# A change to a kernel

A Trainium2 kernel in raw Bass. Each change is traced through the code before it is run; then its result is given, and at the end why.

## The inputs

From the reference program:

~~~python
D_MODEL = 1024
BATCH = 1
SEQ = 2048
DEPTH = 1
DEC_BATCH = 8
DEC_SEQ = 4
PAST_LEN = 2048
PAGE_SIZE = 128
C_CONV = 512
CONV_W = 31
N_HEADS = 8
N_KV_HEADS = 4
HEAD_DIM = 64
Q_PER_KV = N_HEADS // N_KV_HEADS
ATTN_W = N_HEADS * HEAD_DIM
N_IDX_HEADS = 8
IDX_DIM = 64
TOPK_MAX = 256
Q_BLOCK = 128
N_GROUPS = 4
EXP_PER_GROUP = 8
N_EXPERTS = N_GROUPS * EXP_PER_GROUP
EXPERT_TOP_K = 2
D_EXPERT = 256
MOE_BLOCK = 128
DN_ALPHA = (2 * DEPTH) ** 0.25
DN_BETA = (8 * DEPTH) ** -0.25
LN_EPS = 1e-5
SPLIT_SIZES = (C_CONV, C_CONV, N_HEADS * HEAD_DIM, N_KV_HEADS * HEAD_DIM, N_KV_HEADS * HEAD_DIM,
               N_IDX_HEADS * IDX_DIM, IDX_DIM, N_IDX_HEADS, 2 * D_MODEL)
N_IN = sum(SPLIT_SIZES)
SPLIT_POINTS = tuple(np.cumsum(SPLIT_SIZES)[:-1].tolist())
kernel_name = 'hybrid_conformer_dsa_hmoe_step'
~~~

The reference program's inputs, by name, type and shape:

~~~text
x_prompt: float32 [1, 2048, 1024]
x_sample: float32 [8, 4, 1024]
cache_k: float32 [1, 160, 128, 4, 64]
cache_v: float32 [1, 160, 128, 4, 64]
cache_kidx: float32 [1, 160, 128, 64]
state_conv: float32 [1, 8, 30, 512]
page_table: int32 [8, 16]
w_in: float32 [1, 1024, 4680]
b_in: float32 [1, 4680]
conv_w: float32 [1, 31, 512]
conv_b: float32 [1, 512]
conv_ln_g: float32 [1, 512]
conv_ln_b: float32 [1, 512]
w_conv_out: float32 [1, 512, 1024]
w_attn_out: float32 [1, 512, 1024]
w_out: float32 [1, 1024, 1024]
ln1_g: float32 [1, 1024]
ln1_b: float32 [1, 1024]
router_group_w: float32 [1, 1024, 4]
router_group_b: float32 [1, 4]
router_expert_w: float32 [1, 1024, 32]
router_expert_b: float32 [1, 32]
w_gate: float32 [1, 32, 1024, 256]
w_up: float32 [1, 32, 1024, 256]
w_down: float32 [1, 32, 256, 1024]
ln2_g: float32 [1, 1024]
ln2_b: float32 [1, 1024]
~~~

## The kernel

This version passes the check below. Parts that the changes do not touch are left out, as marked.

~~~python
from contextlib import ExitStack
import concourse.bass as bass
from concourse import mybir
F32 = mybir.dt.float32
I32 = mybir.dt.int32
ALU = mybir.AluOpType
ACT = mybir.ActivationFunctionType
AX = mybir.AxisListType
P = 128
D = 1024
KD = D // P
T = 2048
DB, DS = 8, 4
S = DB * DS
# ... lines 15 to 20 left out
NH, NKV, HD = 8, 4, 64
# ... lines 22 to 58 left out
    def sb(self, name, shape, dt=F32):
        return self.ctx.enter_context(self.nc.sbuf_tensor(self.tag + name, shape, dt))
# ... lines 61 to 126 left out
    for first, each, points, last in ((EARLY_AT, 2, ((0, 0), (0, 1), (1, 1)), NE_STEPS),
                                      (LATER_AT, 1, ((0, 0), (0, 1), (1, 0), (1, 1), (2, 0), (2, 1)), len(STEPS))):
# ... lines 129 to 166 left out
def front(nc, c, arena, early, edges, kT, kiT, later, wi_tok):
# ... lines 168 to 170 left out
    with Phase(nc, "p_") as ph:
# ... lines 172 to 231 left out
        turned, x_hi_done, x_kept, acc_full, acc_kept, w_hi_done, glu_done, conv_done = (
            ph.sem(n) for n in ("turned", "x_hi_done", "x_kept", "acc_full", "acc_kept", "w_hi_done", "glu_done", "conv_done"))
# ... lines 234 to 265 left out
        with ph.block() as block:
            @block.sync
            def _(sp):
                w_in = c.inp["w_in"][0].rearrange("(k p) n -> p k n", p=P)
                def weights(n):
# ... lines 271 to 410 left out
            def _(pe):
                def turn(half, j):
                    i = 2 * (8 * half + j)
                    n = rows_in(half, j)
                    pe.wait_ge(x_loaded[j], 16 * (half + 1 if j < 8 else 1))
                    if half and j == 0:
                        pe.wait_ge(scaled, 2)
                    for h in range(2):
                        if i + h >= 4:
                            pe.wait_ge(x_kept, i + h - 3)
                        for k in range(4):
                            f = (4 * h + k) * P
                            m = nc.tensor.transpose(turn_bank[(i + h) % 4][:, k * P:k * P + n], xt[0:n, j, f:f + P], c.ident[0:n, 0:n])
                        m.then_inc(turned, 1)
# ... lines 425 to 430 left out
                def product(n, tb, ks):
# ... lines 432 to 434 left out
                    if ks[0] == 0:
                        if n >= 2:
                            pe.wait_ge(acc_kept, chunks_before(n - 2) + min(tb, HALVES[BLOCKS[n - 2][1]][2] - 1) + 1)
                        if n in (0, NS):
                            pe.wait_ge(x_kept, 16 * half + 2 * min(-(-(tb + 1) * width // P), 8 + half))
                        if n == 1:
                            pe.wait_ge(vec_kept, 2)
                        if n in (NS, NS + 1) and tb == 2:
                            pe.wait_ge(x_kept, 2 * len(XT))
# ... lines 444 to 449 left out
                def history():
                    pe.wait_ge(h_loaded, 32)
                    pe.wait_ge(x_kept, 16)
# ... lines 453 to 474 left out
                def mean(q):
# ... lines 476 to 478 left out
                    if q == 0:
                        pe.wait_ge(x_kept, 16)
# ... lines 481 to 501 left out
                def early_weights(later):
                    if later:
                        pe.wait_ge(x_kept, 2 * len(XT))
# ... lines 505 to 568 left out
            def _(act):
                def turn(half, j):
                    i, n = 2 * (8 * half + j), rows_in(half, j)
                    for h in range(2):
                        act.wait_ge(turned, i + h + 1)
                        if half:
                            act.wait_ge(acc_full, chunks_before(NS - 1) + (1 if j < 4 else 2))
                        nc.scalar.copy(x_hi[:, 4 * h:4 * h + 4, j * P:j * P + n], turn_bank[(i + h) % 4].rearrange("p (k t) -> p k t", k=4)[:, :, 0:n]).then_inc(x_hi_done, 1)
# ... lines 577 to 595 left out
                def keep(t):
# ... lines 597 to 606 left out
                    nc.scalar.copy(ki_tok[0:n, t % 2, :], kw[0:n, 0:HD]).then_inc(t_kept, 1)
# ... lines 608 to 722 left out
            def _(dve):
                ch = Chain(dve, s_chain)
                def turn(half, j):
                    i, n = 2 * (8 * half + j), rows_in(half, j)
                    for h in range(2):
                        dve.wait_ge(x_hi_done, i + h + 1)
                        at = slice(j * P, j * P + n)
                        nc.vector.tensor_tensor(x_lo[:, 4 * h:4 * h + 4, at], turn_bank[(i + h) % 4].rearrange("p (k t) -> p k t", k=4)[:, :, 0:n],
                                                x_hi[:, 4 * h:4 * h + 4, at].bitcast(F32), ALU.subtract).then_inc(x_kept, 1)
                def tables():
# ... lines 733 to 947 left out
    def __init__(self, ph, n, rows=P):
        self.low, self.width, self.mid, self.count, self.step, self.high, self.top, self.need = (
            ph.sb(f"th_{x}", [rows, n]) for x in ("low", "width", "mid", "count", "step", "high", "top", "need"))
# ... lines 951 to 980 left out
PACE = [0, 0, 0, 8, 8, 8, 8, 8, 12, 12, 16, 14, 14, 12, 0, 0]
# ... lines 982 to 1003 left out
def background(g, i):
    t, part = g // 4, g % 4
    first, last = PACE[t] * part // 4, PACE[t] * (part + 1) // 4
# ... lines 1007 to 1020 left out
        turn, half = 0, 0
# ... lines 1022 to 1083 left out
def attend_prompt(nc, c, early, edges, kT, kiT, later, wi_tok):
    at = Counts()
    with Phase(nc, "q_") as ph:
# ... lines 1087 to 1107 left out
        step = ph.sb("step", [P, 2])
# ... lines 1109 to 1143 left out
        with ph.block() as block:
            @block.sync
            def _(sp):
                def load_qi(j):
                    last = len(cuts(seek_length(j - 2), 512)) - 1
                    sp.wait_ge(s_full[last % 2], at.dots[j - 2, 3, last][1])
                    sp.wait_ge(s_full[0], at.dots[j - 2, 3, last // 2 * 2][1])
# ... lines 1151 to 1155 left out
                for i, (first, last) in enumerate(V_CUTS):
                    sp.dma_start(v_tok[:, first:last, :], c.out["v_prompt"][0, 0, first * P:last * P].rearrange("(t p) h d -> p t (h d)", p=P)).then_inc(v_loaded[i], 16)
# ... lines 1158 to 1205 left out
                def turn(g, x):
                    t = g // 4
                    pe.wait_ge(exp_done, 2 * g + x + 1)
                    for a, b in cuts(blocks(t), 4):
                        n = at.turns[g, x, a // 4]
                        bank_free(n)
                        for k in range(a, b):
                            m = nc.tensor.transpose(ps_t[n % 3][:, (k - a) * P:(k - a + 1) * P], sm[:, g % 2, x, k * P:(k + 1) * P], c.ident[:])
                        m.then_inc(t_full, 1)
# ... lines 1215 to 1277 left out
            def _(act):
# ... lines 1279 to 1287 left out
                def keep_turned(g, x):
                    if g:
                        act.wait_ge(pv_done, 2 * g)
                    for a, b in cuts(blocks(g // 4), 4):
                        n = at.turns[g, x, a // 4]
                        act.wait_ge(t_full, n + 1)
                        nc.scalar.copy(pT[:, x, a:b, :], ps_t[n % 3][:, 0:(b - a) * P].rearrange("p (b q) -> p b q", q=P)).then_inc(t_kept, 1)
                def keep_raw(t):
# ... lines 1296 to 1298 left out
                    nc.scalar.copy(o_raw[:, t % 2], ps_o[:]).then_inc(o_kept, 1)
                def keep_out(t):
# ... lines 1301 to 1304 left out
                    nc.scalar.copy(oT_st[:, t % 2], ps_t[n % 3][:].rearrange("p (b q) -> p b q", q=P)).then_inc(t_kept, 1)
# ... lines 1306 to 1331 left out
                def keep_branch(i):
# ... lines 1333 to 1336 left out
                    nc.scalar.copy(conv_b[:, i % 2], ps_t[n % 3][:]).then_inc(t_kept, 1)
# ... lines 1338 to 1371 left out
            def _(dve):
# ... lines 1373 to 1483 left out
                for g in range(NSLOT):
                    t, nxt = g // 4, (g + 1) // 4
                    last, here = (dotted_in(g - 1) if g else None), dotted_in(g)
# ... lines 1487 to 1511 left out
            def _(pool):
# ... lines 1513 to 1559 left out
                for bp in range(2):
                    for x in range(2):
                        pool.indirect_dma_start(index_rows_of(c, bp)[:, x, :], None, c.inp["cache_kidx"][0].rearrange("n (a s) d -> (n a) (s d)", s=SLOTS),
                                                bass.IndirectOffsetOnAxis(ap=c.row_no[:, 2 * bp + x:2 * bp + x + 1], axis=0)).then_inc(c.kid_loaded[bp], 16)
# ... lines 1564 to 1578 left out
def gather_keys(pool, c, dst, u):
    g, t, b = key_unit(u)
    k_rows = c.inp["cache_k"][0].rearrange("n (a s) h d -> (n a) (s h d)", s=4)
    pool.indirect_dma_start(dst, None, k_rows, bass.IndirectOffsetOnAxis(ap=c.row4[:, t, b:b + 1], axis=0)).then_inc(c.k_loaded[u % KR], 16)
# ... lines 1583 to 1607 left out
NG, NE, EPG, F = 4, 32, 8, 256
NL = NG + NE
NTL = NT + 1
CT = 4
HB = P // CT
NHB = (2 * TT - NE) // HB + NE
NBLK = (NHB + CT - 1) // CT
# ... lines 1615 to 1659 left out
def prepare(nc, c, mem, y_s, room, branch_weights, first):
    with Phase(nc, "n_") as ph:
# ... lines 1662 to 1700 left out
        with ph.block() as block:
# ... lines 1702 to 1720 left out
            def _(pool):
                index_rows = c.inp["cache_kidx"][0].rearrange("n (a s) d -> (n a) (s d)", s=SLOTS)
                for bp in range(2, 4):
                    for x in range(2):
                        pool.indirect_dma_start(index_keys_of(bp)[:, x, :], None, index_rows,
                                                bass.IndirectOffsetOnAxis(ap=c.row_no[:, 2 * bp + x:2 * bp + x + 1], axis=0)).then_inc(c.kid_loaded[bp], 16)
# ... lines 1727 to 1745 left out
            def _(pe):
                def index_turn(k):
# ... lines 1748 to 1752 left out
                    for i in range(4):
                        at = (4 * m + i) * 2 * HD
                        last = nc.tensor.transpose(pI[k % 2][:, i * P:(i + 1) * P], index_keys_of(2 * g + b // 2)[:, b % 2, at:at + 2 * HD], c.ident[:])
                    last.then_inc(i_turned, 1)
# ... lines 1757 to 1792 left out
                def turn(u):
                    pe.wait_ge(k_loaded[u % KR], 16 * (u // KR + 1))
                    for gh in range(2):
                        e = 2 * u + gh
                        if e >= 5:
                            pe.wait_ge(kept[(e - 5) % 2], (e - 5) // 2 + 1)
                        elif e >= 3:
                            pe.wait_ge(i_kept[e - 3], 8)
                        for s in range(4):
                            k = s * 2 * P + gh * P
                            m = nc.tensor.transpose(ptk[e % 5][:, s * P:(s + 1) * P], kk[u % KR][:, k:k + P], c.ident[:])
                        m.then_inc(turned, 1)
# ... lines 1805 to 1849 left out
            def _(act):
                def index_keep(k):
                    g, b, m = index_place(k)
                    act.wait_ge(i_turned, k + 1)
                    nc.scalar.copy(index_turned(g)[:, b, m, :], pI[1][:]).then_inc(i_kept[1], 1)
# ... lines 1855 to 1861 left out
                def keep_sums(n):
                    act.wait_ge(sum_full, 4)
                    nc.scalar.copy(natural(n), pD[1][32 * n:32 * n + 32, :].rearrange("r (s p) -> r s p", s=4)).then_inc(sum_kept[1], 1)
                def keep(u):
# ... lines 1866 to 1871 left out
                    nc.scalar.copy(kT[:, j % 2, u % 4, 1, :], ptk[(2 * u + 1) % 5][:]).then_inc(kept[1], 1)
# ... lines 1873 to 1892 left out
            def _(dve):
# ... lines 1894 to 1917 left out
                def weights():
# ... lines 1919 to 1986 left out
def mix(nc, c, mem, y_s, room, wc, wa, branch_weights, first, logits, pk):
    NB = T // 512
    items = [ORDER[4 * b:4 * b + 4] if b < LAST_BLOCK else ORDER[4 * b:] for b in range(NB)]
    with Phase(nc, "x2_") as ph:
# ... lines 1991 to 2030 left out
        pX, pS = ph.ps("X", [P, 512]), ph.ps("S", [P, 512])
        o_weights, affine, made, x_loaded = (ph.sem(n) for n in ("o_weights", "affine", "made", "x_loaded"))
        x1_stored = [ph.sem(f"x1_stored{i}") for i in range(2)]
        ab_full, m_done, c_full, c_kept, var_ready, rstd_ready, x1_ready, x_full, x_kept, r_full, r_kept, s_chain = (
            ph.sem(n) for n in ("ab_full", "m_done", "c_full", "c_kept", "var_ready", "rstd_ready", "x1_ready", "x_full", "x_kept", "r_full", "r_kept",
# ... lines 2036 to 2059 left out
        with ph.block() as block:
            @block.sync
            def _(sp):
# ... lines 2063 to 2088 left out
                for b in range(NB):
                    for f in range(2, KD):
# ... lines 2091 to 2094 left out
                        if b == 0 and f == 3:
                            sp.dma_start(wo[:], w_out[:, NR:KD]).then_inc(o_weights, 16)
# ... lines 2097 to 2134 left out
            def _(pool):
                v_rows = c.inp["cache_v"][0].rearrange("n (a s) h d -> (n a) (s h d)", s=2)
                def values(k):
# ... lines 2138 to 2142 left out
                    for b in range(4):
                        pool.indirect_dma_start(vv[:, k % 2, b, :], None, v_rows,
                                                bass.IndirectOffsetOnAxis(ap=c.row8[:, i, 4 * g + b:4 * g + b + 1], axis=0)).then_inc(v_loaded[k % 2], 16)
# ... lines 2146 to 2161 left out
                nc.gpsimd.iota(pk.order[:], [[0, 1], [-1, NE]], base=NE, channel_multiplier=0, allow_small_or_imprecise_dtypes=True).then_inc(made, 1)
# ... lines 2163 to 2165 left out
                for b in range(NB):
                    for f in range(KD):
                        if b == 0 and f == NR:
# ... lines 2169 to 2171 left out
                            pool.dma_start(rb[:, NG:NL], c.inp["router_expert_b"].to_broadcast([P, NE])).then_inc(affine, 16)
# ... lines 2173 to 2193 left out
            def _(pe):
# ... lines 2195 to 2317 left out
                def turn(n, h):
                    r = rows_of(ORDER[n])
                    if h == 0:
                        pe.wait_ge(x1_ready, n + 1)
                        if n:
                            pe.wait_ge(r_kept, n)
                        if n == 8:
                            pe.wait_ge(mask_used, 7)
                    else:
                        pe.wait_ge(x_kept, 2 * n + (1 if turned_into(n, 1) is pX else 0))
                    for k in range(4):
                        m = nc.tensor.transpose(turned_into(n, h)[:, k * P:k * P + r], x1[0:r, n % 2, (4 * h + k) * P:(4 * h + k + 1) * P], c.ident[0:r, 0:r])
                    m.then_inc(x_full, 1)
                def route(n):
# ... lines 2332 to 2334 left out
                    pe.wait_ge(x_kept, 2 * n + 2)
# ... lines 2336 to 2373 left out
            def _(act):
                def sample(pos):
# ... lines 2376 to 2383 left out
                    if step_of(TURN_AT, (5, 5), pos):
# ... lines 2385 to 2388 left out
                        if t == 4:
                            nc.scalar.copy(pT[0:DS, SLOTS, :], pS[0:DS, 0:P]).then_inc(p_kept, 1)
                        else:
                            nc.scalar.copy(pT[:, 4 * t:4 * t + 4, :], pS[:].rearrange("p (s r) -> p s r", s=4)).then_inc(p_kept, 1)
                    if step_of(OT_AT, (1, 1), pos):
                        g = step_of(OT_AT, (1, 1), pos)[0]
                        act.wait_ge(so_turned, 2 * g + 2)
                        for x in range(2):
                            half = slice(x * HD, (x + 1) * HD)
                            src = pS[half, 0:P].rearrange("d (b k x q) -> d x k b q", b=4, k=CB, x=2)[:, x]
                            nc.scalar.copy(oT_s[half, :, 16 * g:16 * g + 16].rearrange("d k (b q) -> d k b q", b=4), src).then_inc(so_kept, 1)
                    if pos == GATES_AT:
                        act.wait_ge(gs_turned, 4)
                        nc.scalar.copy(gates_s, pB[0]).then_inc(gs_kept, 1)
                def round_weights(k):
                    if k == 0:
                        act.wait_ge(first.wo_loaded, 16)
                    nc.scalar.copy(wo_hi[:, k], wo_raw[:, k]).then_inc(wo_hi_done, 1)
                def round_up(b, f):
                    act.wait_ge(m_done, 8 * b + f + 1)
                    nc.scalar.copy(mT_hi[:, f], raw[:, f % 2]).then_inc(m_hi_done, 1)
                def keep(n, h):
# ... lines 2411 to 2414 left out
                    nc.scalar.copy(x1T[:, 4 * h:4 * h + 4, 0:r], turned_into(n, h).rearrange("p (k t) -> p k t", k=4)[:, :, 0:r]).then_inc(x_kept, 1)
# ... lines 2416 to 2438 left out
            def _(dve):
# ... lines 2440 to 2509 left out
                def logit(n):
# ... lines 2511 to 2513 left out
                    nc.vector.tensor_tensor(logits[0:r, t, :], pX[0:r, 0:NL], rb[0:r], ALU.add).then_inc(r_kept, 1)
# ... lines 2515 to 2591 left out
        self.oh = ph.sb("oh", [P, 2, NTL, NE], mybir.dt.bfloat16)
        self.tops = ph.sb("tops", [P, 2, NTL, 1])
        self.ex = ph.sb("ex", [P, NTL, NG])
# ... lines 2595 to 2619 left out
WS, WD, LAG, FIRST = 4, 5, 3, 2
# ... lines 2621 to 2625 left out
class Weights:
    def __init__(self, ph):
# ... lines 2628 to 2630 left out
        self.d_loaded = [ph.sem(f"d_loaded{a}") for a in range(WD)]
        self.rows = ph.sb("rows", [P, 2, D])
# ... lines 2633 to 2639 left out
def gather_pair(pool, c, w, place, t):
    n = min(P, TT - t * P)
    for a in range(2):
        pool.indirect_dma_start(pair_of(w, t)[0:n, a, :], None, c.yb, bass.IndirectOffsetOnAxis(ap=place[0:n, a, t:t + 1], axis=0)).then_inc(w.ye_loaded[t % YS], 16)
def gather_first_rows(pool, c, w, first_tok):
    pool.indirect_dma_start(w.rows[:, 0, :], None, c.x1, bass.IndirectOffsetOnAxis(ap=first_tok[:, 0:1], axis=0)).then_inc(w.x_loaded[0], 16)
def gather_quarters(pool, c, w, slot_quarter, j):
    quarters = c.x1.rearrange("t (r d) -> (t r) d", r=CT)
    for x in range(CT):
        pool.indirect_dma_start(w.rows[:, j % 2, x * QD:(x + 1) * QD], None, quarters,
                                bass.IndirectOffsetOnAxis(ap=slot_quarter[:, x, j:j + 1], axis=0)).then_inc(w.x_loaded[j % 2], 16)
def load_residual(q, c, last, t):
    n = min(P, TT - t * P)
    q.dma_start(last.z[t][0:n, :], c.x1[t * P:t * P + n, :]).then_inc(last.loaded[t], 16)
def load_gate_up(q, c, w, e, slot):
    for g, name in enumerate(("w_gate", "w_up")):
        src = c.inp[name][0].rearrange("e (p k) f -> p e (k f)", k=KD)
        q.dma_start(w.gu[:, bass.ds(slot, 1), g].rearrange("p a k f -> p a (k f)"), src[:, bass.ds(e, 1)]).then_inc(w.gu_loaded[slot], 16)
def load_down(q, c, w, e, slot):
    src = c.inp["w_down"][0].rearrange("e (k p) d -> p e k d", k=2)
    q.dma_start(w.d[:, bass.ds(slot, 1)], src[:, bass.ds(e, 1)]).then_inc(w.d_loaded[slot], 16)
def route(nc, c, logits, pk, gate, place, slots, tables, last, w):
    expert_of, groups_before = tables
    first_tok, slot_quarter = slots
    BF16 = mybir.dt.bfloat16
    with Phase(nc, "r_") as ph:
# ... lines 2666 to 2695 left out
        with ph.block() as block:
# ... lines 2697 to 2722 left out
            def _(act):
# ... lines 2724 to 2726 left out
                nc.scalar.activation(pk.ex[:], pk.ex[:], ACT.Exp).then_inc(e_done, 1)
                nc.scalar.activation(ratio[:], ratio[:], ACT.Exp).then_inc(e_done, 1)
            @block.tensor
            def _(pe):
# ... lines 2731 to 2734 left out
                nc.tensor.matmul(last_sum[:, 0:NE], ones[:], flat[:, 512:512 + NE], start=True, stop=True).then_inc(sums_full, 1)
                pe.wait_ge(below_made, 2)
                nc.tensor.matmul(last_rank[:, 0:NE], below[:], flat[:, 512:512 + NE], start=True, stop=True).then_inc(rank_full, 1)
                nc.tensor.matmul(first_rank[:], below[:], flat[:, 0:512], start=True, stop=False)
                for t in range(NT - 1):
                    m = nc.tensor.matmul(first_rank[:, (t + 1) * NE:NT * NE].rearrange("p (t e) -> p t e", e=NE), ones[:],
                                         both[:, t:t + 1, :].to_broadcast([P, NT - 1 - t, NE]), start=False, stop=(t == NT - 2))
# ... lines 2742 to 2754 left out
                for x in range(CT):
                    m = nc.tensor.matmul(pquarter[:, x * NBLK:(x + 1) * NBLK], pick_tile[:, x].rearrange("p r s -> p (r s)"), slotf, start=True, stop=True)
                m.then_inc(quarters_full, 1)
            @block.vector
            def _(dve):
                ch = Chain(dve, s_chain)
                for stage in range(3):
                    pick(ch, nc, logits, pk, wk, NT - 1, NT, stage)
                ch.link(nc.vector.tensor_tensor(both[:], pk.oh[:, 0], pk.oh[:, 1], ALU.add))
# ... lines 2764 to 2766 left out
                ch.link(nc.vector.tensor_tensor(ratio[:], pk.tops[:, 1], pk.tops[:, 0], ALU.subtract))
                dve.sem_inc(e_ready, 1)
                dve.wait_ge(sums_full, 2)
                ch.link(nc.vector.tensor_reduce(cnt, all_sum[:].rearrange("p (t e) -> p e t", e=NE), AX.X, ALU.add))
                ch.link(nc.vector.tensor_tensor(cnt, cnt, last_sum[:, 0:NE], ALU.add))
# ... lines 2772 to 2781 left out
                nc.vector.tensor_scalar(exc[:], exc[:], float(NE - 1), None, ALU.min).then_inc(exc_ready, 1)
# ... lines 2783 to 2787 left out
                ch.mark(nc.vector.tensor_copy(expert_of[:], pe_row[0:1, 0:2 * ROWB]))
                dve.wait_ge(rank_full, 2)
                first = start.rearrange("p (a e) -> p a e", a=1)
                ch.mark(nc.vector.tensor_tensor(rank[:, 0:NT], first_rank[:].rearrange("p (t e) -> p t e", e=NE), first.to_broadcast([P, NT, NE]), ALU.add))
                ch.link(nc.vector.tensor_tensor(rank[:, NT], last_rank[:, 0:NE], cnt, ALU.add))
                ch.link(nc.vector.tensor_tensor(rank[:, NT], rank[:, NT], last_sum[:, 0:NE], ALU.subtract))
                ch.link(nc.vector.tensor_tensor(rank[:, NT], rank[:, NT], start, ALU.add))
                for a in range(2):
                    ch.mark(nc.vector.tensor_tensor(el[:, a], pk.oh[:, a], rank[:], ALU.mult))
                ch.sync()
                ch.link(nc.vector.tensor_reduce(placef.rearrange("p a t -> p (a t)"), el[:].rearrange("p a t e -> p (a t) e"), AX.X, ALU.add))
                ch.link(nc.vector.tensor_copy(place[:], placef))
                ch.mark(nc.vector.tensor_scalar(cut[:, :, 0], place[:], P - 1, None, ALU.bitwise_and))
                ch.link(nc.vector.tensor_scalar(cut[:, :, 1], place[:], 7, None, ALU.logical_shift_right))
# ... lines 2802 to 2812 left out
                ch.link(nc.vector.tensor_reduce(gsum[:], pk.ex[:], AX.X, ALU.add))
                ch.link(nc.vector.tensor_scalar(ratio1[:], ratio[:], 1.0, None, ALU.add))
                ch.link(nc.vector.tensor_tensor(gsum[:], gsum[:], ratio1[:], ALU.mult))
                ch.link(nc.vector.reciprocal(gate[:, 0], gsum[:, :, 0]))
                ch.link(nc.vector.tensor_tensor(gate[:, 1], gate[:, 0], ratio[:, :, 0], ALU.mult))
                dve.wait_ge(slots_full, 1)
                nc.vector.tensor_scalar(first_tok[:], pslot[:, 0:1], float(MIDDLE), None, ALU.add).then_inc(slots_known, 1)
                nc.vector.tensor_copy(slotf, pslot[:, 0:NBLK]).then_inc(slots_kept, 1)
                dve.wait_ge(tiles_made, 2 * CT)
# ... lines 2822 to 2832 stand in the diff
        d_own = ph.sb("d_own", [P, 2, D])
        wide = 2 * KD * F
        hT = [c.shared[:, wide:wide + P], c.early[:, 4 * D:4 * D + P]]
        gu_of = [None] + [m.rearrange("p (g k f) -> p g k f", g=2, k=KD) for m in (c.shared[:, 0:wide], c.late[:, 0:wide], c.late[:, wide:2 * wide])]
        d_of = [None] + [c.early[:, i * 2 * D:(i + 1) * 2 * D].rearrange("p (k d) -> p k d", k=2) for i in range(2)] + [d_own]
        pX = [ph.ps(f"X{i}", [P, 512]) for i in range(2)]
        pG = [ph.ps(f"G{i}", [P, 512]) for i in range(2)]
        pH = [ph.ps(f"H{k}", [P, 512]) for k in range(2)]
        pY = ph.ps("Y", [P, 2, 512])
        x_turned, x_kept, gu_full, sg_done, h_done, h_turned, h_kept, y_full, seen, seen_pool, gu_landed, d_landed = (
            ph.sem(n) for n in ("x_turned", "x_kept", "gu_full", "sg_done", "h_done", "h_turned", "h_kept", "y_full", "seen", "seen_pool", "gu_landed", "d_landed"))
        y_kept = ph.sem("y_kept")
        gu_kept, d_kept = ([None] + [ph.sem(f"{n}{x}") for x in range(1, CT)] for n in ("gu_kept", "d_kept"))
        CH = KD // 2
        rounds = (NBLK - 3) // 2
        def tile_of(x):
            return slice(x * HB, (x + 1) * HB)
        def part(k):
            return slice(k * P, (k + 1) * P)
        with ph.block() as block:
            @block.sync
            def _(sp):
                def groups_of(e):
                    return sp.value_load(groups_before[0:1, e:e + 1], min_val=1, max_val=NBLK)
                def next_down(e):
                    sp.wait_ge(y_full, groups_of(e) * 2 * CT + 2 * CT)
                    load_down(sp, c, w, e + WD, e % WD)
# ... lines 2860 to 2863 left out
                for j in range(SURE, NBLK):
                    sp.dma_start(c.yb[j * P:j * P + P, :], c.x1[0:P, :]).then_inc(w.y_filled, 16)
                for e in range(NE - WS):
                    sp.wait_ge(gu_full, groups_of(e) * CT + CT)
                    load_gate_up(sp, c, w, e + WS, e % WS)
                    if e >= LAG:
                        next_down(e - LAG)
                for e in range(NE - WS - LAG, NE - WD):
                    next_down(e)
                for q in range(LAG):
# ... lines 2874 to 2880 stand in the diff
                for t in range(2 * LAG, NEXT):
                    load_residual(sp, c, last, t)
# ... lines 2883 to 2889 stand in the diff
                pool.wait_ge(w.y_stored[0], (live + 1) // 2 * 16 + 16)
                pool.wait_ge(w.y_stored[1], live // 2 * 16 + 16)
                pool.sem_inc(seen_pool, 1)
                for t in range(YEARLY):
                    if t % 2 == 0:
                        pool.wait_ge(gu_full, done[t // 2] * CT + CT)
                        pool.sem_inc(seen_pool, 1)
                    gather_pair(pool, c, w, place, t)
            @block.tensor
            def _(pe):
                pe.sem_inc(gu_full, CT)
                pe.sem_inc(y_full, 2 * CT)
                def turn_first():
                    pe.wait_ge(w.x_loaded[0], 16)
                    for h in range(2):
                        for k in range(4):
# ... lines 2906 to 2912 stand in the diff
                        if k == 0:
                            pe.wait_ge(gu_landed, j + 1)
                        for x in range(CT):
# ... lines 2916 to 2922 stand in the diff
                def turn_hidden(j, k):
                    pe.wait_ge(h_done, 2 * j + (k + 5))
                    pe.wait_ge(h_kept, 2 * j + (k + 1))
                    nc.tensor.transpose(pH[k][:, 0:P], hh[:, part(k)], c.ident[:]).then_inc(h_turned, 1)
                def down(j, e):
                    pe.wait_ge(d_landed, j + 1)
                    for x in range(1, CT):
                        pe.wait_ge(d_kept[x], j + 1)
                    for k in range(2):
                        pe.wait_ge(h_kept, 2 * j + (k + 3))
                        for h in range(2):
# ... lines 2934 to 2936 left out
                            for x in range(CT):
                                cols = slice(h * 512, (h + 1) * 512)
                                weights = d_of[x][:, k, cols] if x else w.d[:, bass.ds(e % WD, 1), k, cols].rearrange("p a f -> p (a f)")
                                m = nc.tensor.matmul(pY[tile_of(x), h, :], hT[k][:, tile_of(x)], weights, start=(k == 0), stop=(k == 1))
                                if k == 1:
                                    m.then_inc(y_full, 1)
                def first_of_group(j):
# ... lines 2944 to 2952 stand in the diff
                with pe.Fori(0, rounds) as i:
                    step(2 * i + 1, 1)
                    step(2 * i + 2, 0)
                for s in range(2 * rounds + 1, NBLK):
                    step(s, s % 2)
                for k in range(2):
                    turn_hidden(NBLK - 1, k)
                down(NBLK - 1, first_of_group(NBLK - 1))
            @block.scalar
            def _(act):
                act.sem_inc(y_kept, 1)
                for b in range(2):
                    act.sem_inc(w.y_stored[b], 16)
                for slot in range(WS):
                    act.sem_inc(w.gu_loaded[slot], 32)
                for slot in range(WD):
                    act.sem_inc(w.d_loaded[slot], 16)
# ... lines 2970 to 2978 stand in the diff
                        act.wait_ge(w.gu_loaded[slot], (e + (WS - slot)) // WS * 32 + 32)
                    act.sem_inc(gu_landed, 1)
# ... lines 2981 to 2992 stand in the diff
                    nc.scalar.activation(sg[:], pG[b][:, 0:F], ACT.Silu).then_inc(sg_done, 1)
                def keep_y(i, b, j):
                    act.wait_ge(w.y_stored[b], 16 * i + 16)
                    act.wait_ge(y_full, 2 * CT * j + 4 * CT)
                    nc.scalar.copy(y[:, b, :], pY[:].rearrange("p h d -> p (h d)")).then_inc(y_kept, 1)
                def store(b, j):
# ... lines 2999 to 3020 stand in the diff
                act.wait_ge(w.y_filled, 16 * (NBLK - SURE))
                with act.Fori(SURE // 2, rounds) as i:
                    step(2 * i + 1, 1, i)
                    step(2 * i + 2, 0, i)
                for s in range(2 * rounds + 1, NBLK):
                    step(s, s % 2, (s - 1) // 2, s + 1 < NBLK)
                keep_y((NBLK - 1) // 2, (NBLK - 1) % 2, NBLK - 1)
                store((NBLK - 1) % 2, NBLK - 1)
            @block.vector
            def _(dve):
                dve.sem_inc(h_done, 4)
                dve.sem_inc(h_kept, 2)
                def middle_of(j):
                    return [None] + [dve.value_load(expert_of[0:1, bass.ds(CT * j + x, 1)], min_val=0, max_val=NE - 1) for x in range(1, CT - 1)]
                def gated(b, j, k):
# ... lines 3036 to 3038 left out
                    nc.vector.tensor_tensor(hh[:, at], sg[:, at], pG[b][:, F + k * P:F + (k + 1) * P], ALU.mult).then_inc(h_done, 1)
                def keep_hidden(j, k):
                    dve.wait_ge(h_turned, 2 * j + (k + 1))
                    dve.wait_ge(y_full, 2 * CT * j + 2 * CT)
                    nc.vector.tensor_copy(hT[k], pH[k][:, 0:P]).then_inc(h_kept, 1)
                def copy_gate_up(j, e):
                    dve.wait_ge(gu_landed, j + 1)
                    for q in range(CH):
                        for x in range(1, CT - 1):
                            nc.vector.tensor_copy(gu_of[x][:, :, 2 * q:2 * q + 2, :].rearrange("p g k f -> p g (k f)"),
# ... lines 3049 to 3089 stand in the diff
    rows = [min(P, TT - t * P) for t in range(NTL)]
    H = D // 2
    with Phase(nc, "o_") as ph:
        squares = ph.sb("squares", [P, D], mybir.dt.bfloat16)
        diag = ph.sb("diag", [P, ZS, 2, P])
        total, mean, var, eps = ph.sb("total", [P, NTL]), ph.sb("mean", [P, NTL]), ph.sb("var", [P, NTL]), ph.sb("eps", [P, 1])
# ... lines 3096 to 3099 left out
        def z(t):
            return last.z[t]
        gain, bias = w.rows[:, 0, :], w.rows[:, 1, :]
        with ph.block() as block:
            @block.sync
            def _(sp):
                for t, n in enumerate(rows):
                    if t + NEXT < NTL:
                        load_residual(sp, c, last, t + NEXT)
# ... lines 3109 to 3155 left out
            def _(pool):
                for t in range(YEARLY, YA):
                    gather_pair(pool, c, w, place, t)
                nc.gpsimd.memset(eps[:], -0.5).then_inc(made, 1)
                pool.wait_ge(made, 1)
                for t, n in enumerate(rows):
# ... lines 3162 to 3166 left out
                    if t + YA < NTL:
                        if t + YA >= YS:
                            pool.wait_ge(z_full, 2 * (t + YA - YS) + 2)
                        gather_pair(pool, c, w, place, t + YA)
            @block.vector
            def _(dve):
                def sum_up(t):
                    n = rows[t]
                    dve.wait_ge(last.loaded[t], 16)
# ... lines 3176 to 3207 left out
def build(nc, inp, out, upto=99, skip=()):
# ... lines 3209 to 3215 left out
    c.yb = nc.dram_tensor("yb", (NBLK * P, D), F32).ap()
# ... lines 3217 to 3219 left out
    with Phase(nc, "g_") as g:
# ... lines 3221 to 3240 left out
        with Phase(nc, "b_") as ph:
            logits = ph.sb("logits", [P, NTL, NL])
            gate = ph.sb("gate", [P, 2, NTL])
            place = ph.sb("place", [P, 2, NTL], I32)
            pk = Picks(ph)
            with Phase(nc, "y_") as ph2:
# ... lines 3247 to 3255 left out
                if upto >= 7:
                    mix(nc, c, mem, y_s, room, wc, wa, branch_weights, first, logits, pk)
            with Phase(nc, "l_") as ph3:
                last = Ctx()
                tables = [ph3.sb(n, [1, k], I32) for n, k in (("expert_of", CT * NBLK), ("groups_before", NE))]
                slots = first_tok, slot_quarter = ph3.sb("first_tok", [P, 1], I32), ph3.sb("slot_quarter", [P, CT, NBLK], I32)
                last.loaded = [ph3.sem(f"loaded{t}") for t in range(NTL)]
                w = Weights(ph3)
                last.z = ([w.d[:, (LATE + i // 2) % WD, i % 2] for i in range(2 * LAG)] + [c.late[:, i * D:(i + 1) * D] for i in range(8)]
                          + [c.shared[:, i * D:(i + 1) * D] for i in range(2)] + [w.d[:, (LATE + LAG) % WD, 0]])
# ... lines 3266 to 3272 stand in the diff
    import numpy as _np
    import concourse.bacc as _bacc
    from concourse import mybir as _mybir
    from concourse.bass_utils import run_bass_kernel_spmd as _run
    nc = _bacc.Bacc("TRN2", target_bir_lowering=False, num_devices=1)
    arrays, inp = {}, {}
# ... lines 3279 to 3286 left out
~~~

## The check

Each version is built for the chip and then run in the instruction-level simulator with its race detector on. The run must end, and the outputs must be finite and agree with the reference within bounds. A version can fail by a data race, a semaphore race, a deadlock, NaN or inf, wrong values, a read of memory that it has not written, or a refusal by the build. The simulator fills memory that was never written with NaN and refuses most reads of bytes that still belong to an earlier tile.

## Change 1, to the kernel above

~~~diff
--- before.py
+++ after.py
@@ -2822,11 +2822,14 @@
                 dve.wait_ge(quarters_full, 1)
                 nc.vector.tensor_scalar(slot_quarter[:].rearrange("p x j -> p (x j)"), pquarter[:, 0:CT * NBLK], float(CT), quarter_of,
                                         ALU.mult, ALU.add).then_inc(quarters_known, 1)
-def experts(nc, c, slot_quarter, tables, place, last, w):
+def experts(nc, c, slot_quarter, tables, place, last, w, logits, pk):
     expert_of, groups_before = tables
     with Phase(nc, "e_") as ph:
         xg = w.rows
-        xT = ph.sb("xT", [P, KD, P])
+        xT_own = ph.sb("xT", [P, KD, P])
+        xT_rest = [m.rearrange("p (k t) -> p k t", k=KD // 2) for m in (logits[:].rearrange("p t n -> p (t n)")[:, 0:512],
+                                                                       pk.oh[:].rearrange("p a t e -> p (a t e)")[:, 0:1024].bitcast(F32))]
+        xT = [[xT_own[:, 0:4], xT_own[:, 4:8]], xT_rest]
         sg = ph.sb("sg", [P, F])
         hh = ph.sb("hh", [P, F])
         y = ph.sb("y", [P, 2, D])
@@ -2874,7 +2877,7 @@
                     sp.wait_ge(y_full, groups_of(LATE + q) * 2 * CT + 2 * CT)
                     for t in range(2 * q, 2 * q + 2):
                         load_residual(sp, c, last, t)
-                sp.wait_ge(x_kept, NBLK + 1)
+                sp.wait_ge(x_kept, 2 * NBLK)
                 sp.dma_start(w.rows[:, 0, :], c.inp["ln2_g"].to_broadcast([P, D])).then_inc(w.affine_loaded, 16)
                 sp.dma_start(w.rows[:, 1, :], c.inp["ln2_b"].to_broadcast([P, D])).then_inc(w.affine_loaded, 16)
                 sp.wait_ge(gu_full, CT * NBLK + CT)
@@ -2883,7 +2886,7 @@
             @block.gpsimd
             def _(pool):
                 for j in range(2, NBLK):
-                    pool.wait_ge(x_kept, j)
+                    pool.wait_ge(x_kept, 2 * j - 2)
                     gather_quarters(pool, c, w, slot_quarter, j)
                 live = pool.value_load(groups_before[0:1, NE - 1:NE], min_val=1, max_val=NBLK)
                 done = [pool.value_load(groups_before[0:1, NE - WS + slot:NE - WS + slot + 1], min_val=1, max_val=NBLK) for slot in range(WS - 1)]
@@ -2906,7 +2909,7 @@
                             m = nc.tensor.transpose(pX[h][:, part(k)], xg[:, 0, 4 * h + k:D:KD], c.ident[:])
                         m.then_inc(x_turned, 1)
                 def up(slot, j, e):
-                    pe.wait_ge(x_kept, j + 2)
+                    pe.wait_ge(x_kept, 2 * j + 2)
                     pe.wait_ge(h_done, 2 * j + 2)
                     pe.sem_inc(seen, 1)
                     for k in range(KD):
@@ -2916,7 +2919,7 @@
                             if x and k % 2 == 0:
                                 pe.wait_ge(gu_kept[x], CH * j + (k // 2 + 1))
                             weights = gu_of[x][:, :, k, :] if x else w.gu[:, bass.ds(e % WS, 1), :, k, :].rearrange("p a g f -> p (a g) f")
-                            m = nc.tensor.matmul(pG[slot][tile_of(x), :].rearrange("p (g f) -> p g f", g=2), xT[:, k, tile_of(x)], weights,
+                            m = nc.tensor.matmul(pG[slot][tile_of(x), :].rearrange("p (g f) -> p g f", g=2), xT[slot][k // 4][:, k % 4, tile_of(x)], weights,
                                                  start=(k == 0), stop=(k == KD - 1))
                             if k == KD - 1:
                                 m.then_inc(gu_full, 1)
@@ -2944,9 +2947,9 @@
                     return pe.value_load(expert_of[0:1, bass.ds(CT * j, 1)], min_val=0, max_val=NE - 1)
                 def step(s, b):
                     e, earlier = first_of_group(s), first_of_group(s - 1)
-                    up(b, s, e)
                     for k in range(2):
                         turn_hidden(s - 1, k)
+                    up(b, s, e)
                     down(s - 1, earlier)
                 turn_first()
                 up(0, 0, first_of_group(0))
@@ -2970,9 +2973,9 @@
                 def keep_first():
                     for h in range(2):
                         act.wait_ge(x_turned, h + 1)
-                        nc.scalar.copy(xT[:, 4 * h:4 * h + 4, :], pX[h][:].rearrange("p (k t) -> p k t", k=4)).then_inc(x_kept, 1)
-                def last_of(j):
-                    return act.value_load(expert_of[0:1, bass.ds(CT * j + CT - 1, 1)], min_val=0, max_val=NE - 1)
+                        nc.scalar.copy(xT[0][h], pX[h][:].rearrange("p (k t) -> p k t", k=4)).then_inc(x_kept, 1)
+                def last_of(j, x=CT - 1):
+                    return act.value_load(expert_of[0:1, bass.ds(CT * j + x, 1)], min_val=0, max_val=NE - 1)
                 def copy_gate_up(e):
                     x = CT - 1
                     for slot in range(WS):
@@ -2981,12 +2984,12 @@
                     for q in range(CH):
                         nc.scalar.copy(gu_of[x][:, :, 2 * q:2 * q + 2, :].rearrange("p g k f -> p g (k f)"),
                                        w.gu[:, bass.ds(e % WS, 1), :, 2 * q:2 * q + 2, :].rearrange("p a g k f -> p (a g) (k f)")).then_inc(gu_kept[x], 1)
-                def copy_down(e):
-                    x = CT - 1
+                def copy_down(e, earlier):
                     for slot in range(WD):
                         act.wait_ge(w.d_loaded[slot], (e + (WD - slot)) // WD * 16 + 16)
                     act.sem_inc(d_landed, 1)
-                    nc.scalar.copy(d_of[x].rearrange("p k d -> p (k d)"), w.d[:, bass.ds(e % WD, 1)].rearrange("p a k d -> p (a k d)")).then_inc(d_kept[x], 1)
+                    for x, ex in ((CT - 2, earlier), (CT - 1, e)):
+                        nc.scalar.copy(d_of[x].rearrange("p k d -> p (k d)"), w.d[:, bass.ds(ex % WD, 1)].rearrange("p a k d -> p (a k d)")).then_inc(d_kept[x], 1)
                 def silu(b, j):
                     act.wait_ge(gu_full, CT * j + 2 * CT)
                     act.wait_ge(h_done, 2 * j + 4)
@@ -2999,22 +3002,22 @@
                     act.wait_ge(y_kept, j + 2)
                     act.dma_start(c.yb[bass.ds(j * P, P), :], y[:, b, :]).then_inc(w.y_stored[b], 16)
                 def step(s, b, i, more=True):
-                    e = last_of(s)
+                    e, earlier = last_of(s), last_of(s, CT - 2)
                     if more:
                         after = last_of(s + 1)
                     silu(b, s)
                     if more:
                         copy_gate_up(after)
                     keep_y(i, 1 - b, s - 1)
-                    copy_down(e)
                     store(1 - b, s - 1)
+                    copy_down(e, earlier)
                 nc.scalar.activation(sg[:, 0:1], c.ident[:, 0:1], ACT.Silu)
-                e, after = last_of(0), last_of(1)
+                e, earlier, after = last_of(0), last_of(0, CT - 2), last_of(1)
                 keep_first()
                 copy_gate_up(e)
                 silu(0, 0)
                 copy_gate_up(after)
-                copy_down(e)
+                copy_down(e, earlier)
                 with act.Fori(0, SURE // 2) as i:
                     step(2 * i + 1, 1, i)
                     step(2 * i + 2, 0, i)
@@ -3049,41 +3052,44 @@
                                                   w.gu[:, bass.ds(e[x] % WS, 1), :, 2 * q:2 * q + 2, :].rearrange("p a g k f -> p (a g) (k f)")).then_inc(gu_kept[x], 1)
                 def copy_down(j, e):
                     dve.wait_ge(d_landed, j + 1)
-                    for x in range(1, CT - 1):
+                    for x in range(1, CT - 2):
                         nc.vector.tensor_copy(d_of[x].rearrange("p k d -> p (k d)"), w.d[:, bass.ds(e[x] % WD, 1)].rearrange("p a k d -> p (a k d)")).then_inc(d_kept[x], 1)
                 def turn(slot, landed, j):
-                    dve.wait_ge(gu_full, CT * j + CT)
+                    if j is not None:
+                        dve.wait_ge(gu_full, CT * j)
                     dve.wait_ge(w.x_loaded[slot], landed)
-                    nc.vector.transpose(xT[:].rearrange("p k (x s) -> p k x s", x=CT),
-                                        xg[:, slot, :].rearrange("p (x f k) -> p k x f", x=CT, k=KD)).then_inc(x_kept, 1)
+                    rows = xg[:, slot, :].rearrange("p (x f k) -> p k x f", x=CT, k=KD)
+                    for h in range(2):
+                        nc.vector.transpose(xT[slot][h].rearrange("p k (x s) -> p k x s", x=CT), rows[:, 4 * h:4 * h + 4]).then_inc(x_kept, 1)
                 def step(s, b, landed, more=True):
                     e = middle_of(s)
                     if more:
                         after = middle_of(s + 1)
-                    for k in range(2):
-                        keep_hidden(s - 1, k)
-                    if more:
-                        turn(1 - b, landed, s + 1)
                     for k in range(2):
                         gated(b, s, k)
                     if more:
                         copy_gate_up(s + 1, after)
                     dve.wait_ge(y_full, 2 * CT * s + 2 * CT)
                     copy_down(s, e)
+                    for k in range(2):
+                        keep_hidden(s, k)
+                    if landed is not None:
+                        turn(b, landed, s + 2)
                 e, after = middle_of(0), middle_of(1)
                 copy_gate_up(0, e)
-                turn(1, 16 * CT, 1)
+                turn(1, 16 * CT, None)
                 for k in range(2):
                     gated(0, 0, k)
                 copy_gate_up(1, after)
                 copy_down(0, e)
+                for k in range(2):
+                    keep_hidden(0, k)
+                turn(0, 16 + 16 * CT, 2)
                 with dve.Fori(0, rounds) as i:
-                    step(2 * i + 1, 1, 16 * CT * i + (16 + 16 * CT))
-                    step(2 * i + 2, 0, 16 * CT * i + 2 * 16 * CT)
+                    step(2 * i + 1, 1, 16 * CT * i + 2 * 16 * CT)
+                    step(2 * i + 2, 0, 16 * CT * i + (16 + 2 * 16 * CT))
                 for s in range(2 * rounds + 1, NBLK):
-                    step(s, s % 2, 16 * CT * ((s + 1) // 2) + (16 if s % 2 else 16 * CT), s + 1 < NBLK)
-                for k in range(2):
-                    keep_hidden(NBLK - 1, k)
+                    step(s, s % 2, 16 * CT * ((s + 2) // 2) + (16 * CT if s % 2 else 16) if s + 2 < NBLK else None, s + 1 < NBLK)
 ZS = 3
 STORES = [16 * ((NBLK + 1 - b) // 2) + 16 for b in range(2)]
 def combine(nc, c, gate, place, last, w):
@@ -3266,7 +3272,7 @@
                 if upto >= 8:
                     route(nc, c, logits, pk, gate, place, slots, tables, last, w)
                 if upto >= 9:
-                    experts(nc, c, slot_quarter, tables, place, last, w)
+                    experts(nc, c, slot_quarter, tables, place, last, w, logits, pk)
                 if upto >= 10:
                     combine(nc, c, gate, place, last, w)
 def kernel(**inputs):
~~~

### Trace

1. Hunks in order.
- `experts` gains `logits, pk`; `xT` becomes two slots of two halves. Slot 0 is `xT_own`; slot 1 aliases `logits[:, 0:512]` and `pk.oh[:, 0:1024].bitcast(F32)`.
- sp: `x_kept` wait becomes `2 * NBLK`.
- pool: `x_kept` wait becomes `2 * j - 2`.
- PE `up`: waits `x_kept >= 2j+2`, reads `xT[slot]`.
- PE `step`: `turn_hidden(s-1)` moves before `up(s)`.
- ACT `keep_first` writes `xT[0][h]`; `last_of` takes `x`.
- ACT `copy_down` copies x=2 and x=3 and follows `store`.
- DVE `copy_down` keeps x=1 only; `turn` makes two transposes and waits `gu_full >= CT*j`; `step` is reordered and turns group s+2.
- `build` passes the new arguments.

2. Constants. With T=2048, S=32, take TT=2080, NTL=17: NHB=(4160-32)//32+32=161, NBLK=41, rounds=19. The loops cover s=1..38, the tails s=39,40. `logits` holds 17*36=612 fp32 per partition, at least 512. `pk.oh` holds 2*17*32=1088 bf16; 1024 of them give 512 fp32 at offset 0. Both views are [P,4,128] fp32 in SBUF. The printed reads of `logits` and `pk.oh` are in `route`, an earlier phase; the printed lines of `combine` use neither. `turn(1, ..., None)` writes both halves before `up(1)` reads them. SBUF does not grow.

3. `x_kept`. ACT gives 2 for group 0; DVE gives 2 per group in order, so after group j the count is 2j+2. Groups 1 and 2 come from the preamble, s=1..38 turn groups 3..40, and s=39,40 have `landed` None. The total is 82=2*NBLK, which meets the sp wait. The pool wait for j=2 is 2 (group 0 kept), for j=40 it is 78 (group 38 turned): the previous user of the `xg` slot.
Can ACT and DVE increments mix, so that `up(0)`'s wait for 2 is met by DVE? `turn(1,...,None)` has no `gu_full` wait. Before it stands `copy_gate_up(0, e)` with `dve.wait_ge(gu_landed, 1)`, and ACT increments `gu_landed` after `keep_first()`. That `act.sem_inc` is a sequencer instruction; the Trainium skill, PSUM page, says such an increment follows dispatch, not completion. The old `turn(1, 64, 1)` waited `gu_full >= 8`, which needs `up(0)`, which needs `x_kept >= 2`. That wait is gone.

4. Follow this. DVE after `gu_landed >= 1`: eight `tensor_copy` instructions, then `x_loaded[1] >= 64`, then the first transpose increments `x_kept`. ACT's two copies wait only on `x_turned`; nothing waits on their completion before `act.sem_inc(gu_landed, 1)`. One hidden line, `for slot` body at 2977-2978, is not printed, but the printed part waits only on `w.gu_loaded`. So no semaphore path orders ACT's increments 1 and 2 before DVE's first. `pe.wait_ge(x_kept, 2)` and `pool.wait_ge(x_kept, 2)` could then be met by one ACT and one DVE increment, or by DVE's two. In time this is improbable, since the ACT copies are dispatched first and DVE has eight copies of 1024 elements to run. As an ordering, it is absent: DVE's wait is on a sequencer increment that does not cover the copies. This suspicion stays open as an ambiguous wait.

5. `landed` values. Slot 0: 16 for group 0, 64 per later gather; group 2 needs 80, matching `16 + 16*CT`. Odd s=2i+1 turns group 2i+3: 64(i+2), matching. Even s=2i+2 turns group 2i+4: 16+64(i+2), matching. Could gather j+2 inflate the count? It waits for `turn(j)`, so no.

6. `xT` reuse. `turn(b, ..., s+2)` overwrites the slot `up(s)` read. `gu_full` after `up(s)` is 4s+8; the wait is 4(s+2)=4s+8. Exact. For group 2 the wait of 8 also orders it after `keep_first`.

7. `hT` and `pH`. `keep_hidden(s,k)` waits `h_turned >= 2s+k+1` and `y_full >= 8s+8` (`down(s-1)` complete). `turn_hidden(j,k)` waits `h_done >= 2j+k+5` (`gated(j,k)`) and `h_kept >= 2j+k+1`, i.e. `keep_hidden(j-1,k)`. `keep_hidden` runs once per s=0..40. The overwrite of `hh` by `gated(s)` depends on lines 3036-3038, left out; PE now issues `turn_hidden(s-1)` before `up(s)`.

8. Deadlock, first trips. PE: `up(0)`, `turn_hidden(0)`, `up(1)`, `down(0)`. DVE: `gated(0)`, `copy_gate_up(1)` needs `gu_landed >= 2`, given by ACT after `silu(0)`; `copy_down(0)` needs `d_landed >= 1`, given next; `keep_hidden(0)` needs only `turn_hidden(0)`; `turn(2)` needs gather 2. `up(1)` needs `x_kept >= 4` and `gu_kept`: both given. `down(0)` has `d_kept` 1..3 and `h_kept`.
Middle trip s: ACT `silu(s)`, `copy_gate_up(s+1)`, `keep_y(s-1)` needs `down(s-1)`, whose inputs come from step s-1; then `copy_down(s)`. DVE `gated(s)`, `copy_gate_up(s+1)`, `y_full`, `copy_down(s)`, `keep_hidden(s)` needs `turn_hidden(s)`, which PE issues right after `down(s-1)`. `up(s+1)` needs `turn(s+1)` from DVE step s-1. The sp loader waits on `gu_full` and `y_full` counts that are unchanged, and `copy_gate_up(s+1)` still needs at most `up(s)` and `down(s-1)`. No cycle. The last trip ends with `keep_hidden(40)` then `down(40)`.

9. `d_of[2]` on ACT. Its reader `down(s-1)` is complete by `keep_y`'s wait `y_full >= 8(s-1)+16`. `d_kept[2]` has one producer, one per group. The source expert `earlier` is loaded under the `d_loaded` waits for `e`, the later one; reload of that `w.d` slot waits `y_full` of the group's `down`, which waits `d_kept[2]`. Closed. `gu_of` overwrites: ACT after `silu(s)`'s `gu_full` wait, DVE after `gated(s)`.

10. Operands. The half transposes write [P,4,4,32] from `rows[:, 4h:4h+4]`, fp32 SBUF both sides, same strides as the whole. The ACT step holds three loaded values instead of two; a register total cannot be formed.

11. Weighing. Counts, slots, aliases and progress all close. The one open item is steps 3-4: dropping the `gu_full` wait from the first DVE `turn` leaves its `x_kept` increments linked to ACT's only through `act.sem_inc(gu_landed, 1)`, which is not a completion signal, while PE and pool wait for exactly 2. The missing edge exists on every schedule and is met at the start of `experts`, so the detector is expected to flag the wait as one that different increments can meet. A pass follows if it counts ACT queue order as ordering; a data race on `xT[0]` is the lesser reading.

Verdict before the run: it fails with a semaphore race (chance of passing: 35 in 100).

### Result

The version failed with a semaphore race.

~~~text
SemaphoreRace: DVE (I-26921) increments semaphore 170:e_x_kept from 2 to 3 and is not ordered after Pool (I-23899)'s wait for it >= 2, which can be met by Activation (I-25523) (incremented it to 1), Activation (I-25525) (incremented it to 2) and also by Activation (I-25523) (incremented it to 1) and this update: on hardware the wait may pass after either.
~~~

## Trying a fix

Steps 3 and 4 found it: DVE I-26921, the first half of `turn(1, 16 * CT, None)`, raises `e_x_kept` from 2 to 3, ordered after neither Pool I-23899's wait nor Activation I-25525's increment to 2. DVE must wait for those two counts first.

~~~diff
--- before.py
+++ after.py
@@ -3078,4 +3078,5 @@
                 e, after = middle_of(0), middle_of(1)
                 copy_gate_up(0, e)
+                dve.wait_ge(x_kept, 2)
                 turn(1, 16 * CT, None)
                 for k in range(2):
~~~

DVE's first increment now follows both Activation increments, so Pool's and PE's waits for 2 have one meaning; later increments follow in DVE order. `keep_first` needs only `x_turned`, so no cycle arises, and all counts and space stay. The remaining risk is a second fault, hidden until now, in the reordered steps: for instance `hh` or `gu_of` reuse resting on left-out lines, or too few ACT registers. A pass is more likely. Chance of passing: 83 in 100.

The patched version passed the check.

The pass confirms that the ambiguous wait is gone and that no further fault shows in this check; the patched version was not run on a chip. The patch cures the fault: both ACT increments now precede DVE's first. It gives up only the chance of the first `turn` starting before ACT's copies complete. That `turn` still need not wait for `up(0)`, as the change intended. The reuse of `hh` and `gu_of`, which the try named as a risk, does not rest on left-out lines. Before `gated(s)`, DVE has waited for `h_turned` in `keep_hidden(s - 1, k)`. Before its `copy_gate_up(s + 1, after)` copies, DVE waits for the count of `gu_landed` that ACT gives only after `silu(s)` has waited for `up(s)` through `gu_full`.

## Why change 1 failed

In the passing kernel the first DVE `turn(1, 16 * CT, 1)` waited for `gu_full >= 8`, reached only after `up(0)`, which itself waited for `x_kept >= 2`. So only ACT could supply those counts.

The rule for a wait for at least a count: an increment that the wait did not count is safe when it is ordered after the wait, or after the increments that the wait counted. The patch supplies the second order.

The Trainium skill, PSUM page, says a sequencer instruction waits only for dispatch of earlier work, so `act.sem_inc(gu_landed, 1)` proves no copy complete on a chip either. The room for a wrong value in `xT[0][1]` is small: `up(0)` reads it from k=4 on, after its waits on `gu_kept[3]`, which ACT copies queued behind `keep_first` raise (not run).

The trace in hindsight. Steps 3 and 4 decided it: step 3 found the dropped `gu_full >= 8` wait, and step 4 named `pool.wait_ge(x_kept, 2)` as open to one ACT plus one DVE increment. Step 4 is false in one place: it calls a line of ACT's `copy_gate_up` at 2977-2978 hidden, but the diff prints those lines (`x = CT - 1`, `for slot in range(WS):`) and the kernel prints the loop body, the wait on `w.gu_loaded[slot]`, so the missing edge can be read in full. The result settles step 11's doubt: the detector did not take ACT queue order before `act.sem_inc(gu_landed, 1)` as ordering. The patched version passed, which bears out the progress argument of step 8 in the simulator. Step 7 is false where it makes the overwrite of `hh` by `gated(s)` depend on the left-out lines 3036-3038: the printed `h_turned` waits of `keep_hidden(s - 1, k)` already stand before it in DVE order. Step 2 assumed TT=2080 and NTL=17; step 10 formed no register total.

To carry over. When a change drops or skips a wait before an increment of a semaphore that another engine also increments, list each wait that does not count this increment. Check that the increment is ordered either after that wait or after the increments that the wait counted; a bare `sem_inc` behind the copies does not order anything after their completion.
